# A change to a kernel

A Trainium2 kernel in raw Bass. Each change is traced through the code before it is run; then its result is given, and at the end why.

## The inputs

From the reference program:

~~~python
D_MODEL = 1024
BATCH = 1
SEQ = 512
DEPTH = 2
CHUNK = 64
Q_BLOCK = 128
HEAD_DIM = 64
A_HEADS = 4
A_V_DIM = 2 * HEAD_DIM
B_HEADS = 8
B_KV_HEADS = 2
B_GROUP = B_HEADS // B_KV_HEADS
WINDOW = 128
W_CHUNKS = WINDOW // CHUNK
BAND = (W_CHUNKS + 1) * CHUNK
C_HEADS = 8
IDX_HEADS = 4
IDX_DIM = 32
TOPK_MAX = 256
NUM_BUCKETS = 32
MAX_DISTANCE = 1024
REL_HEADS = A_HEADS + B_HEADS + C_HEADS
N_BRANCH = 3
BRANCH_WIDTH = 512
N_GROUPS = 4
EXPERTS_PER_GROUP = 4
N_EXPERTS = N_GROUPS * EXPERTS_PER_GROUP
TOP_E = 2
EXPERT_FF = 256
EPS = 1e-6
NEG = -1e30
COL_SIZES = (A_HEADS * 2 * HEAD_DIM, A_HEADS * 2 * HEAD_DIM, A_HEADS * A_V_DIM,
             B_HEADS * HEAD_DIM, B_KV_HEADS * HEAD_DIM, B_KV_HEADS * HEAD_DIM,
             C_HEADS * HEAD_DIM, HEAD_DIM, HEAD_DIM,
             IDX_HEADS * IDX_DIM, IDX_DIM, IDX_HEADS)
IN_COLS = sum(COL_SIZES)
kernel_name = 'hybrid_chunk_causal_block'
_drawn_inputs = setup_inputs
def setup_inputs(seed: int = 0) -> dict:
    key = jax.random.key(seed)
    ks = jax.random.split(key, 20)
    def nrm(k, shape, scale):
        return jax.random.normal(k, shape, jnp.float32) * scale
    return {
        'x': nrm(ks[0], (BATCH, SEQ, D_MODEL), 1.0),
        'rel_bias': nrm(ks[1], (NUM_BUCKETS, REL_HEADS), 0.5),
        'norm_mix_g': 1.0 + nrm(ks[2], (DEPTH, D_MODEL), 0.05),
        'w_in': nrm(ks[3], (DEPTH, D_MODEL, IN_COLS), D_MODEL ** -0.5),
        'qk_norm_g': 1.0 + nrm(ks[4], (DEPTH, N_BRANCH, 2, HEAD_DIM), 0.05),
        'diff_lambda': nrm(ks[5], (DEPTH, 4, HEAD_DIM), 0.1),
        'diff_subln_g': 1.0 + nrm(ks[6], (DEPTH, A_V_DIM), 0.05),
        'sinks': nrm(ks[7], (DEPTH, B_HEADS), 0.5),
        'w_branch': nrm(ks[8], (DEPTH, N_BRANCH, BRANCH_WIDTH, D_MODEL), BRANCH_WIDTH ** -0.5),
        'w_gate': nrm(ks[9], (DEPTH, D_MODEL, N_BRANCH * D_MODEL), D_MODEL ** -0.5),
        'b_gate': nrm(ks[10], (DEPTH, N_BRANCH * D_MODEL), 0.02),
        'w_out': nrm(ks[11], (DEPTH, D_MODEL, D_MODEL), D_MODEL ** -0.5),
        'norm_ffn_g': 1.0 + nrm(ks[12], (DEPTH, D_MODEL), 0.05),
        'w_router_group': nrm(ks[13], (DEPTH, D_MODEL, N_GROUPS), D_MODEL ** -0.5),
        'b_router_group': nrm(ks[14], (DEPTH, N_GROUPS), 0.01),
        'w_router_expert': nrm(ks[15], (DEPTH, D_MODEL, N_EXPERTS), D_MODEL ** -0.5),
        'b_router_expert': nrm(ks[16], (DEPTH, N_EXPERTS), 0.01),
        'w_ff_gate': nrm(ks[17], (DEPTH, N_EXPERTS, D_MODEL, EXPERT_FF), D_MODEL ** -0.5),
        'w_ff_up': nrm(ks[18], (DEPTH, N_EXPERTS, D_MODEL, EXPERT_FF), D_MODEL ** -0.5),
        'w_ff_down': nrm(ks[19], (DEPTH, N_EXPERTS, EXPERT_FF, D_MODEL), EXPERT_FF ** -0.5),
    }
def setup_inputs(seed=0):
    import zlib
    import numpy as np
    out = dict(_drawn_inputs(seed))
    spreads = {}
    factors = {'sinks': 8.0, 'b_gate': 2.763, 'b_router_group': 3.116, 'b_router_expert': 3.148}
    for name, (base, spread) in spreads.items():
        noise = np.random.default_rng([zlib.crc32(name.encode()), seed]).standard_normal(out[name].shape)
        drawn = base * np.exp(spread * noise) if base else spread * noise
        out[name] = __import__('jax').numpy.asarray(drawn.astype(out[name].dtype))
    for name, factor in factors.items():
        out[name] = (out[name] * factor).astype(out[name].dtype)
    return out
~~~

## The kernel

This version passes the check below. Parts that the changes do not touch are left out, as marked.

~~~python
import math
from contextlib import ExitStack
import numpy as np
import concourse.bass as bass
from concourse import mybir
F32 = mybir.dt.float32
F32R = mybir.dt.float32r
I32 = mybir.dt.int32
ALU = mybir.AluOpType
ACT = mybir.ActivationFunctionType
AX = mybir.AxisListType
P = 128
D_MODEL, SEQ, DEPTH = 1024, 512, 2
CHUNK, HD = 64, 64
A_HEADS, B_HEADS, B_KV, C_HEADS = 4, 8, 2, 8
IDX_HEADS, IDX_DIM = 4, 32
TOP_K = min(256, SEQ // 4)
N_BUCKETS, MAX_DIST = 32, 1024
REL_HEADS = A_HEADS + B_HEADS + C_HEADS
N_BRANCH, WIDTH = 3, 512
N_GROUPS, PER_GROUP = 4, 4
N_EXPERTS = N_GROUPS * PER_GROUP
FF = 256
# ... lines 24 to 27 left out
TT = SEQ // P
KT = D_MODEL // P
RAW_SLOTS = 3
UNIT_KT = 2
# ... lines 32 to 38 stand in the diff
RING = 6
PIECES = 3
P_CHUNKS = [("I", 2816, 292), ("Aq", 0, 512), ("Ak", 512, 512), ("Bq", 1536, 512),
            ("Bkv", 2048, 256), ("Cq", 2304, 512), ("Av", 1024, 512)]
UNITS_K = KT // UNIT_KT
T_BLOCKS = {"I": 3, "Aq": 4, "Ak": 4, "Av": 0, "Bq": 4, "Bkv": 2, "Cq": 4}
ROW_MIX, ROW_FFN, ROW_BGATE, ROW_QK, ROW_SUBLN, N_ROWS = 0, 8, 16, 40, 46, 47
class Branch:
    def __init__(self, n, name, heads, lag, per_block, fill, first_head, first_job, first_fill, groups):
        self.n, self.name, self.heads, self.lag, self.per_block = n, name, heads, lag, per_block
# ... lines 49 to 53 left out
        at = first_fill
# ... lines 55 to 71 left out
        total, over = self.fill * self.jobs, self.slots - SPARE
# ... lines 73 to 116 left out
def hybrid_block(nc, x, rel_bias, norm_mix_g, w_in, qk_norm_g, diff_lambda, diff_subln_g, sinks, w_branch,
# ... lines 118 to 125 left out
    def sb(name, shape, dt=F32):
        return ctx.enter_context(nc.sbuf_tensor(name, shape, dt))
    def sem(name):
        return ctx.enter_context(nc.semaphore(name))
    with ctx:
        X = sb("X", [P, TT, D_MODEL])
# ... lines 132 to 134 left out
        raw = sb("raw", [P, RAW_SLOTS, UNIT_KT, 512])
        w_hi = sb("w_hi", [P, 2, UNIT_KT, 512], F32R)
        w_lo = sb("w_lo", [P, 2, UNIT_KT, 512], F32R)
        ptmp = sb("ptmp", [P, TT, 512])
        sq = sb("sq", [P, 2, 512])
        work = sb("work", [P, RING, 4, SEQ])
# ... lines 141 to 147 left out
        score = sb("score", [P, P * (2 + 3 + 4)])
# ... lines 149 to 154 stand in the diff
        oT_lo = sb("oT_lo", [P, 4, SEQ], F32R)
        o_rows = sb("o_rows", [P, 2, TT, P])
        probs = sb("probs", [P, 4, SEQ])
        pT = sb("pT", [P, 2, SEQ])
        ident = sb("ident", [P, P])
# ... lines 160 to 173 left out
        row_rs = sb("row_rs", [P, 2, TT])
# ... lines 175 to 180 stand in the diff
        job_max = sb("job_max", [P, 4, 2])
# ... lines 182 to 191 left out
        rt = score[:, 0:256].rearrange("p (a n) -> p a n", a=16)
# ... lines 193 to 196 left out
        both = score[:, 592:656].rearrange("p (t e) -> p t e", t=TT)
        pick_token = score[:, 848:976].rearrange("p (k t e) -> p k t e", k=2, t=TT)
# ... lines 199 to 203 left out
        tokens = sb("tokens", [P, TT])
        falling = sb("falling", [P, 4])
        rank = sb("rank", [P, 2, TT])
        eid = sb("eid", [P, 2, TT])
        row = sb("row", [P, 2, TT])
        y_row = sb("y_row", [P, 2, TT], I32)
        weight = sb("weight", [P, 2, TT])
# ... lines 211 to 229 stand in the diff
        G = banks[0:4]
        S = banks[4:6]
        T = banks[6:8]
# ... lines 233 to 236 left out
        xn_dram = nc.dram_tensor("normed_dram", (SEQ, D_MODEL), F32, kind="Internal").ap()
        y_dram = nc.dram_tensor("expert_rows_dram", ((N_EXPERTS + MAX_OVER) * CAPACITY, D_MODEL), F32, kind="Internal").ap()
# ... lines 239 to 273 left out
        chunk_copied = sem("chunk_copied")
        squared = sem("squared")
        reduced = sem("reduced")
        cms_done = sem("cms_done")
        crs_done = sem("crs_done")
# ... lines 279 to 303 left out
        rexp_out = sem("rexp_out")
# ... lines 305 to 315 left out
        piece_in = [sem(f"piece_in{i}") for i in range(RING)]
        first_half = sem("first_half")
        gathered = [sem("gathered0"), sem("gathered1")]
        et_turned = sem("et_turned")
        et_act = sem("et_act")
        et_dve = sem("et_dve")
        gu_done = sem("gu_done")
        silu_done = sem("silu_done")
        hid_done = sem("hid_done")
        hid_turned = sem("hid_turned")
        hidT_done = sem("hidT_done")
        down_done = sem("down_done")
        y_act = sem("y_act")
        y_dve = sem("y_dve")
        y_out = [sem(f"y_out{i}") for i in range(4)]
        y_back = [sem(f"y_back{t}") for t in range(TT)]
        added = sem("added")
        spare_out = sem("spare_out")
# ... lines 334 to 340 left out
                      slots_in, slots_counted, slots_known]
# ... lines 342 to 348 stand in the diff
        e_got = sem("e_got")
        e_turned = sem("e_turned")
        e_et = sem("e_et")
        e_gu = sem("e_gu")
        e_silu = sem("e_silu")
        e_hid = sem("e_hid")
        e_hid_turned = sem("e_hid_turned")
        e_hidT = sem("e_hidT")
# ... lines 357 to 366 stand in the diff
            sp.wait_ge(meet_done, 4)
            for s in sems:
                sp.sem_clear(s)
            sp.sem_clear(meet_done)
            sp.sem_inc(meet_go, 1)
            sp.wait_ge(meet_ack, 4)
            sp.sem_clear(meet_go)
            sp.sem_clear(meet_ack)
        def meet(eng, point):
            meet_done, meet_go, meet_ack = point
            eng.drain()
# ... lines 378 to 383 stand in the diff
            kind = unit[0]
            if kind == "in":
                _, c0, w = P_CHUNKS[unit[1]]
# ... lines 387 to 405 left out
        block = ctx.enter_context(nc.Block())
        @block.sync
        def _(sp):
# ... lines 409 to 436 left out
            with sp.Fori(0, DEPTH) as l:
# ... lines 438 to 467 left out
                for n in range(PIECES * N_EXPERTS):
# ... lines 469 to 480 left out
                    else:
                        sp.dma_start(work[:, slot].rearrange("p (k c) n -> p k (c n)", k=2),
                                     layer_of(w_ff_down, l)[:, e].rearrange("a (k p) n -> p (a k) n", p=P)
                                     ).then_inc(piece_in[slot], 16)
# ... lines 485 to 508 stand in the diff
        @block.gpsimd
        def _(pool):
            nc.gpsimd.memset(ones[:, :], 1.0)
            nc.gpsimd.memset(half_neg[:, :], -0.5).then_inc(pre_half, 1)
            def pow_step(dst, src, n):
                return nc.gpsimd.tensor_tensor(dst, src, half_neg[:, 0:n], ALU.pow)
            def split(n):
# ... lines 516 to 521 left out
                nc.gpsimd.tensor_scalar(w_hi[:, two, :, 0:w], raw[:, slot, :, 0:w], 1.0, 0.0,
                                        ALU.mult, ALU.add).then_inc(split_hi, 1)
                pool.wait_ge(split_hi, n + 1)
# ... lines 525 to 547 stand in the diff
                            pow_step(o_rs[:, b % 2, :], o_ms[:, b % 2, :], TT).then_inc(ors_done, 1)
                pool.wait_ge(ms_done, 2)
                pow_step(row_rs[:, 1, :], row_ms[:, 1, :], TT).then_inc(rs_done, 1)
                pool.wait_ge(slots_known, 1)
                pool.wait_ge(xn_out, 16)
                for e in range(N_EXPERTS):
                    if e >= 2:
                        pool.wait_ge(et_turned, 2 * (e - 1))
                    nc.gpsimd.indirect_dma_start(
                        out=gather_rows[:, e % 2, :], out_offset=None, in_=xn_dram,
# ... lines 558 to 575 stand in the diff
                    for k in range(2):
                        nc.gpsimd.indirect_dma_start(
                            out=gather_back[2 * t + k], out_offset=None, in_=y_dram,
# ... lines 579 to 584 left out
        def _(pe):
# ... lines 586 to 638 left out
            def chunk_turns(c):
# ... lines 640 to 642 left out
                for b in range(T_BLOCKS[name]):
                    n = fills[0]
                    if n >= 2:
# ... lines 646 to 652 stand in the diff
                i, h = 1 + n // IDX_HEADS, n % IDX_HEADS
                if n == 0:
                    pe.wait_ge(t_free, T_BLOCKS["I"])
# ... lines 656 to 792 left out
            with pe.Fori(0, DEPTH) as l:
                fills[0] = 0
                pe.wait_ge(par, 16 * 6)
                nc.tensor.transpose(T[1][:, 0:N_ROWS], prow[:, :], ident[0:N_ROWS, 0:N_ROWS]).then_inc(par_turned, 1)
                norm_turns(0)
# ... lines 798 to 804 stand in the diff
# ... lines 805 to 843 left out
                for e in range(N_EXPERTS + 1):
                    if e < N_EXPERTS:
                        gate_up(e)
                    if e == 0:
                        pe.wait_ge(over_summed, 1)
                        nc.tensor.matmul(T[1][:, 0:N_EXPERTS], ones[:, :], tile_sum[:, :], start=True,
# ... lines 850 to 855 stand in the diff
                        down(e - 1)
                    if e < N_EXPERTS:
# ... lines 858 to 903 stand in the diff
# ... lines 904 to 918 left out
# ... lines 919 to 925 stand in the diff
                        act.wait_ge(t_done, fills_before)
                    ps = G[t]
                    if name == "Av":
# ... lines 929 to 947 stand in the diff
                        act.wait_ge(reduced, n_sq[0] - 1)
                    nc.scalar.activation(sq[:, n_sq[0] % 2, 0:w], ps[:, 0:w], ACT.Square).then_inc(squared, 1)
                    n_sq[0] += 1
# ... lines 951 to 956 stand in the diff
                    n = fills[0]
                    act.wait_ge(t_done, n + 1)
                    src = T[n % 2][:, :]
# ... lines 960 to 1049 left out
            with act.Fori(0, DEPTH) as l:
# ... lines 1051 to 1063 left out
                for c in range(len(P_CHUNKS)):
                    if c >= 1:
                        turned_out(c - 1)
# ... lines 1067 to 1072 stand in the diff
                    attention(br_)
                    if br_.name == "A":
                        rows = x.rearrange("b t d -> (b t) d")
# ... lines 1076 to 1089 left out
                for e in range(N_EXPERTS + 1):
# ... lines 1091 to 1096 left out
                        et_out(e + 1)
# ... lines 1098 to 1120 stand in the diff
            links = [0]
            def link(ins):
                links[0] += 1
                ins.then_inc(dve, 1)
                v.wait_ge(dve, links[0])
# ... lines 1126 to 1156 left out
            def chunk_stats(c):
# ... lines 1158 to 1167 left out
                nc.vector.tensor_scalar(head_ms[:, c % 2, 0:heads * TT], head_ss[:, c % 2, 0:heads * TT],
                                        1.0 / HD, EPS, ALU.mult, ALU.add).then_inc(cms_done, 1)
                n_cms[0] += 1
# ... lines 1171 to 1189 stand in the diff
            def index_score(i):
# ... lines 1191 to 1207 left out
            def top_round(i, r):
                nk = P * (i + 1)
                s = score[:, block_at[i]:block_at[i] + nk]
                link(nc.vector.max(top8[:, :], s))
                link(nc.vector.match_replace(s, top8[:, :], s, LOWEST))
                if r == TOP_K // 8 - 1:
                    link(nc.vector.tensor_scalar(s, s, TAKEN_BELOW, NEG, ALU.is_ge, ALU.mult))
# ... lines 1215 to 1390 left out
            def route_rest():
# ... lines 1392 to 1412 left out
                from_zero, past, more, expert = (over_calc[:, n, :] for n in range(4))
                link(nc.vector.tensor_scalar(from_zero, top8[:, :], 1.0, None, ALU.subtract))
# ... lines 1415 to 1423 stand in the diff
                    link(nc.vector.scalar_tensor_tensor(block, rank[:, :, :], (m + 1) * CAPACITY - 0.5, block,
                                                        ALU.is_gt, ALU.add))
# ... lines 1426 to 1435 left out
                link(nc.vector.tensor_tensor(moved, moved, eid[:, :, :], ALU.add))
                link(nc.vector.scalar_tensor_tensor(row[:, :, :], moved, float(CAPACITY), rank[:, :, :], ALU.mult,
# ... lines 1438 to 1451 stand in the diff
                    v.wait_ge(gu_done, e - 1)
                nc.vector.tensor_copy(et[:, e % 2, 512:1024], S[1][:, :]).then_inc(et_dve, 1)
            def experts():
                et_out(0)
                route_rest()
                for e in range(N_EXPERTS + 1):
# ... lines 1458 to 1470 left out
                    if e < N_EXPERTS:
                        v.wait_ge(hid_turned, e + 1)
# ... lines 1473 to 1478 stand in the diff
                    for k in range(2):
                        nc.vector.scalar_tensor_tensor(X[:, t, :], gather_back[2 * t + k], weight[:, k, t:t + 1],
# ... lines 1481 to 1483 left out
            for g in range(4):
                nc.vector.memset(falling[:, g:g + 1], float(4 - g))
# ... lines 1486 to 1491 stand in the diff
                v.wait_ge(pre_cp, h + 1)
# ... lines 1493 to 1497 left out
            with v.Fori(0, DEPTH) as l:
# ... lines 1499 to 1520 left out
                for c in range(len(P_CHUNKS)):
# ... lines 1522 to 1525 left out
                    if P_CHUNKS[c][0] != "Av":
                        chunk_scale(c)
# ... lines 1528 to 1537 stand in the diff
                for group in dense_groups([("y", 2)]):
# ... lines 1539 to 1550 left out
# ... lines 1551 to 1587 stand in the diff
    rel = np.arange(SPAN) - (SEQ - 1)
    half = N_BUCKETS // 2
# ... lines 1590 to 1624 left out
~~~

## The check

Each version is built for the chip and then run in the instruction-level simulator with its race detector on. The run must end, and the outputs must be finite and agree with the reference within bounds. A version can fail by a data race, a semaphore race, a deadlock, NaN or inf, wrong values, a read of memory that it has not written, or a refusal by the build. The simulator fills memory that was never written with NaN and refuses most reads of bytes that still belong to an earlier tile.

## Change 1, to the kernel above

~~~diff
--- before.py
+++ after.py
@@ -32,7 +32,7 @@
 SPAN = 640
 CAPACITY = P
 POW_AFTER = (3, 5, 7, 8)
-CHUNK_ROUNDS = 4
+ROUNDS_AT = {1: 8, 2: 10, 3: 2, 4: 12, 5: 10}
 SPARE = 3
 MAX_OVER = 2 * SEQ // (CAPACITY + 1)
 MORE = SEQ // CAPACITY - 1
@@ -149,6 +149,7 @@
         top8 = sb("top8", [P, 8])
         mixed = sb("mixed", [P, KT, SEQ])
         xn = mixed[:, :, :].rearrange("p (t a) n -> p t (a n)", a=2)
+        chunk_rows = (ptmp[:, :, :], mixed[:, 0:TT, :])
         ytmp = sb("ytmp", [P, SEQ])
         bias_sel = ytmp
         oT_hi = sb("oT_hi", [P, 4, SEQ], F32R)
@@ -175,6 +176,7 @@
         head_ss = sb("head_ss", [P, 2, 32])
         head_ms = sb("head_ms", [P, 2, 32])
         head_rs = sb("head_rs", [P, 2, 32])
+        head_step = sb("head_step", [P, 32])
         o_ss = sb("o_ss", [P, 2, TT])
         o_ms = sb("o_ms", [P, 2, TT])
         o_rs = sb("o_rs", [P, 2, TT])
@@ -211,19 +213,21 @@
         tile_sum = sb("tile_sum", [P, N_EXPERTS])
         over_list = sb("over_list", [P, 8], I32)
         over_expert = sb("over_expert", [P, 8], I32)
-        a_calc = sb("a_calc", [P, 4, 2, TT])
-        a_cmp = sb("a_cmp", [P, 2, TT, 8])
-        over_calc = sb("over_calc", [P, 4, 8])
-        over_shift = sb("over_shift", [P, 8])
-        e_rank = sb("e_rank", [P, 2, TT])
-        e_token = sb("e_token", [P, 2, TT])
-        e_slot = sb("e_slot", [P, 1], I32)
+        spare = raw[:, 1].rearrange("p a n -> p (a n)")
+        over_calc = spare[:, 0:32].rearrange("p (a n) -> p a n", a=4)
+        a_calc = spare[:, 32:64].rearrange("p (a k t) -> p a k t", a=4, k=2)
+        a_cmp = spare[:, 64:128].rearrange("p (k t n) -> p k t n", k=2, t=TT)
+        over_token = spare[:, 128:192].rearrange("p (k t n) -> p k t n", k=2, t=TT)
+        block_rank = spare[:, 192:200].rearrange("p (k t) -> p k t", k=2)
+        listed_ids = sb("listed_ids", [P, 8])
+        over_slot = sb("over_slot", [P, 8], I32)
         slot_token = sb("slot_token", [P, N_EXPERTS], I32)
         gather_rows = probs[:, :, :].rearrange("p (b a) n -> p b (a n)", b=2)
         et = ptmp[:, :, :].rearrange("p (b a) n -> p b (a n)", b=2)
         gather_back = [xn[:, t, :] for t in range(TT)] + [gather_rows[:, 0, :], gather_rows[:, 1, :],
                                                           et[:, 0, :], et[:, 1, :]]
         slot_id = o_rows[:, 0, 0, :]
+        over_onehot = raw[:, 0].rearrange("p a (t s) -> p a t s", s=CAPACITY)
         slot_onehot = sq[:, :, :].rearrange("p a (t s) -> p a t s", s=CAPACITY)
         gain_row = bias[:, :, :].rearrange("p a n -> p (a n)")
         banks = [ctx.enter_context(nc.psum_tensor(f"bank{i}", [P, 512], F32)) for i in range(8)]
@@ -342,7 +346,6 @@
         late_sems = [dve, rexp_in, rexp_out, over_summed, over_counted, over_known, *piece_in, first_half, *gathered,
                      et_turned, et_act, et_dve, gu_done, silu_done, hid_done, hid_turned, hidT_done, down_done, y_act,
                      y_dve, *y_out, *y_back, added, spare_out, rows_known]
-        e_piece = [sem(f"e_piece{i}") for i in range(PIECES)]
         e_hot = sem("e_hot")
         e_counted = sem("e_counted")
         e_known = sem("e_known")
@@ -357,10 +360,8 @@
         e_down = sem("e_down")
         e_rows = sem("e_rows")
         e_out = sem("e_out")
-        e_dve = sem("e_dve")
-        expert_sems = [*e_piece, e_hot, e_counted, e_known, e_got, e_turned, e_et, e_gu, e_silu, e_hid, e_hid_turned,
-                       e_hidT, e_down, e_rows, e_out, e_dve]
-        expert_end = [sem("expert_done"), sem("expert_go"), sem("expert_ack")]
+        late_sems += [e_hot, e_counted, e_known, e_got, e_turned, e_et, e_gu, e_silu, e_hid, e_hid_turned, e_hidT,
+                      e_down, e_rows, e_out]
         layer_end = [sem("layer_done"), sem("layer_go"), sem("layer_ack")]
         def meet_and_clear(sp, point, sems):
             meet_done, meet_go, meet_ack = point
@@ -378,6 +379,12 @@
             eng.sem_inc(meet_done, 1)
             eng.wait_ge(meet_go, 1)
             eng.sem_inc(meet_ack, 1)
+        def over_blocks(eng, block_step):
+            with ExitStack() as nest:
+                for i in range(MAX_OVER):
+                    over = eng.value_load(over_list[0:1, i:i + 1], min_val=0, max_val=N_EXPERTS * MORE)
+                    nest.enter_context(eng.If(over > 0))
+                    block_step(i)
         def layer_of(w, l):
             return w[bass.ds(l, 1)]
         def unit_source(unit, l):
@@ -485,24 +492,29 @@
                 sp.wait_ge(down_done, 2 * 2)
                 for s in early_sems:
                     sp.sem_clear(s)
-                sp.wait_ge(down_done, 2 * (N_EXPERTS - 1))
                 sp.wait_ge(over_known, 1)
-                any_over = sp.value_load(over_list[0:1, 0:1], min_val=0, max_val=N_EXPERTS * MORE)
-                with sp.If(any_over > 0):
-                    with sp.Fori(0, MAX_OVER) as i:
-                        over = sp.value_load(over_list[0:1, bass.ds(i, 1)], min_val=0, max_val=N_EXPERTS * MORE)
-                        with sp.If(over > 0):
-                            e = sp.value_load(over_expert[0:1, bass.ds(i, 1)], min_val=0, max_val=N_EXPERTS - 1)
-                            le = l * N_EXPERTS + e
-                            for part in range(2):
-                                for half, w in enumerate((w_ff_gate, w_ff_up)):
-                                    src = w.rearrange("l e d f -> (l e) d f")[bass.ds(le, 1), part * 512:(part + 1) * 512, :]
-                                    sp.dma_start(work[:, part, :, half * FF:(half + 1) * FF],
-                                                 src.rearrange("a (k p) n -> p (a k) n", p=P)).then_inc(e_piece[part], 16)
+                def over_weights(i):
+                    e = sp.value_load(over_expert[0:1, i:i + 1], min_val=0, max_val=N_EXPERTS - 1)
+                    le = l * N_EXPERTS + e
+                    for part in range(PIECES):
+                        n = PIECES * (N_EXPERTS + i) + part
+                        slot = n % RING
+                        if i < 2:
+                            used, per = ((first_half, 1), (gu_done, 1), (down_done, 2))[part]
+                            sp.wait_ge(used, per * (N_EXPERTS - 1 + i))
+                        else:
+                            used, per = ((e_gu, 1), (e_gu, 1), (e_down, 2))[part]
+                            sp.wait_ge(used, per * (i - 1))
+                        if part < 2:
+                            for half, w in enumerate((w_ff_gate, w_ff_up)):
+                                src = w.rearrange("l e d f -> (l e) d f")[bass.ds(le, 1), part * 512:(part + 1) * 512, :]
+                                sp.dma_start(work[:, slot, :, half * FF:(half + 1) * FF],
+                                             src.rearrange("a (k p) n -> p (a k) n", p=P)).then_inc(piece_in[slot], 16)
+                        else:
                             src = w_ff_down.rearrange("l e f d -> (l e) f d")[bass.ds(le, 1)]
-                            sp.dma_start(work[:, 2].rearrange("p (k c) n -> p k (c n)", k=2),
-                                         src.rearrange("a (k p) n -> p (a k) n", p=P)).then_inc(e_piece[2], 16)
-                            meet_and_clear(sp, expert_end, expert_sems)
+                            sp.dma_start(work[:, slot].rearrange("p (k c) n -> p k (c n)", k=2),
+                                         src.rearrange("a (k p) n -> p (a k) n", p=P)).then_inc(piece_in[slot], 16)
+                over_blocks(sp, over_weights)
                 meet_and_clear(sp, layer_end, late_sems)
             sp.dma_start(out.rearrange("b (t p) d -> p (b t) d", p=P), X[:, :, :]).then_inc(pre_x, 16)
             sp.wait_ge(pre_x, 32)
@@ -525,23 +537,14 @@
                 nc.gpsimd.tensor_tensor(w_lo[:, two, :, 0:w], raw[:, slot, :, 0:w],
                                         w_hi[:, two, :, 0:w].bitcast(F32), ALU.subtract).then_inc(split_done, 1)
             pool.wait_ge(pre_half, 2)
-            normed = [i for i, (name, _, _) in enumerate(P_CHUNKS) if name != "Av"]
             with pool.Fori(0, DEPTH) as l:
                 pool.wait_ge(ms_done, 1)
                 pow_step(row_rs[:, 0, :], row_ms[:, 0, :], TT).then_inc(rs_done, 1)
                 split(0)
                 split(1)
                 n_gate0 = unit_at[("gate", 0, 0, 0)]
-                powed = 0
                 for n in range(2, len(units)):
                     split(n)
-                    if n < n_gate0 + 4 and n % UNITS_K == 1 and n // UNITS_K - 1 in normed:
-                        c = n // UNITS_K - 1
-                        w = 8 * TT if P_CHUNKS[c][0] in ("Aq", "Ak", "Bq", "Cq") else 2 * TT
-                        if P_CHUNKS[c][0] == "I":
-                            w = TT
-                        pool.wait_ge(cms_done, normed.index(c) + 1)
-                        pow_step(head_rs[:, c % 2, 0:w], head_ms[:, c % 2, 0:w], w).then_inc(crs_done, 1)
                     for b in range(4):
                         if n == n_gate0 + POW_AFTER[b]:
                             pool.wait_ge(oms_done, b + 1)
@@ -558,18 +561,19 @@
                         in_offset=bass.IndirectOffsetOnAxis(ap=slot_token[:, e:e + 1], axis=0)
                     ).then_inc(gathered[e % 2], 16)
                 pool.wait_ge(over_known, 1)
-                any_over = pool.value_load(over_list[0:1, 0:1], min_val=0, max_val=N_EXPERTS * MORE)
+                def over_gather(i):
+                    pool.wait_ge(e_known, 1)
+                    if i == 0:
+                        pool.wait_ge(et_turned, 2 * (N_EXPERTS - 1))
+                    else:
+                        pool.wait_ge(e_turned, 2 * i)
+                    nc.gpsimd.indirect_dma_start(
+                        out=gather_rows[:, 0, :], out_offset=None, in_=xn_dram,
+                        in_offset=bass.IndirectOffsetOnAxis(ap=over_slot[:, i:i + 1], axis=0)).then_inc(e_got, 16)
+                    pool.wait_ge(e_out, 16 * (i + 1))
+                over_blocks(pool, over_gather)
                 for i in range(4):
                     pool.wait_ge(y_out[i], 16 * N_EXPERTS // 4)
-                with pool.If(any_over > 0):
-                    with pool.Fori(0, MAX_OVER) as i:
-                        over = pool.value_load(over_list[0:1, bass.ds(i, 1)], min_val=0, max_val=N_EXPERTS * MORE)
-                        with pool.If(over > 0):
-                            pool.wait_ge(e_known, 1)
-                            nc.gpsimd.indirect_dma_start(
-                                out=gather_rows[:, 0, :], out_offset=None, in_=xn_dram,
-                                in_offset=bass.IndirectOffsetOnAxis(ap=e_slot[:, 0:1], axis=0)).then_inc(e_got, 16)
-                            meet(pool, expert_end)
                 pool.wait_ge(rows_known, 1)
                 pool.wait_ge(spare_out, 32)
                 for t in range(TT):
@@ -646,7 +650,7 @@
                         pe.wait_ge(t_free, n - 1)
                     for t in range(TT):
                         last = nc.tensor.transpose(T[n % 2][:, t * P:(t + 1) * P],
-                                                   ptmp[:, t, b * P:(b + 1) * P], ident[:, :])
+                                                   chunk_rows[c % 2][:, t, b * P:(b + 1) * P], ident[:, :])
                     last.then_inc(t_done, 1)
                     fills[0] += 1
             def index_logit(n):
@@ -798,7 +802,7 @@
                 pe.wait_ge(nlo_done, KT)
                 for c in range(len(P_CHUNKS)):
                     def between(u, t, c=c):
-                        if c >= 1 and u == 2 and t == 0:
+                        if c >= 1 and u == (2 if c == 1 else 3) and t == 0:
                             chunk_turns(c - 1)
                         if c == 1 and u == 3:
                             index_logit(t)
@@ -850,6 +854,13 @@
                                          stop=True).then_inc(over_counted, 1)
                     if e == 1:
                         pe.wait_ge(over_known, 1)
+                    if e == 4:
+                        pe.wait_ge(e_hot, 1)
+                        for k in range(2):
+                            for t in range(TT):
+                                last = nc.tensor.matmul(T[1][:, 384:392], over_onehot[:, k, t, :], over_token[:, k, t, :],
+                                                        start=(k + t == 0), stop=(k == 1 and t == TT - 1))
+                        last.then_inc(e_counted, 1)
                     if e + 1 < N_EXPERTS:
                         turn_gathered(e + 1)
                     if e >= 1:
@@ -858,46 +869,40 @@
                         turn_hidden(e)
                 pe.wait_ge(y_act, N_EXPERTS)
                 pe.wait_ge(y_dve, N_EXPERTS)
-                any_over = pe.value_load(over_list[0:1, 0:1], min_val=0, max_val=N_EXPERTS * MORE)
-                with pe.If(any_over > 0):
-                    with pe.Fori(0, MAX_OVER) as i:
-                        over = pe.value_load(over_list[0:1, bass.ds(i, 1)], min_val=0, max_val=N_EXPERTS * MORE)
-                        with pe.If(over > 0):
-                            pe.wait_ge(e_hot, 1)
-                            for k in range(2):
-                                for t in range(TT):
-                                    last = nc.tensor.matmul(T[1][:, 0:1], slot_onehot[:, k, t, :], e_token[:, k, t:t + 1],
-                                                            start=(k + t == 0), stop=(k == 1 and t == TT - 1))
-                            last.then_inc(e_counted, 1)
-                            pe.wait_ge(e_got, 16)
-                            for a in range(2):
-                                for q in range(4):
-                                    dt = 4 * a + q
-                                    last = nc.tensor.transpose(S[a][:, q * P:(q + 1) * P],
-                                                               gather_rows[:, 0, dt * P:(dt + 1) * P], ident[:, :])
-                                last.then_inc(e_turned, 1)
-                            pe.wait_ge(e_et, 2)
-                            for part in range(2):
-                                pe.wait_ge(e_piece[part], 32)
-                                for kk in range(4):
-                                    kt = 4 * part + kk
-                                    last = nc.tensor.matmul(G[0][:, :], et[:, 0, kt * P:(kt + 1) * P],
-                                                            work[:, part, kk, :], start=(kt == 0), stop=(kt == KT - 1))
-                            last.then_inc(e_gu, 1)
-                            pe.wait_ge(e_hid, 1)
-                            for f in range(2):
-                                last = nc.tensor.transpose(T[0][:, f * P:(f + 1) * P],
-                                                           sq[:, 0, FF + f * P:FF + (f + 1) * P], ident[:, :])
-                            last.then_inc(e_hid_turned, 1)
-                            pe.wait_ge(e_hidT, 1)
-                            pe.wait_ge(e_piece[2], 16)
-                            w = work[:, 2].rearrange("p (k c) n -> p k (c n)", k=2)
-                            for c in range(2):
-                                for f in range(2):
-                                    last = nc.tensor.matmul(G[2 + c][:, :], pT[:, 0, f * P:(f + 1) * P],
-                                                            w[:, f, c * 512:(c + 1) * 512], start=(f == 0), stop=(f == 1))
-                                last.then_inc(e_down, 1)
-                            meet(pe, expert_end)
+                def over_block(i):
+                    pe.wait_ge(e_got, 16 * (i + 1))
+                    for a in range(2):
+                        for q in range(4):
+                            dt = 4 * a + q
+                            last = nc.tensor.transpose(S[a][:, q * P:(q + 1) * P],
+                                                       gather_rows[:, 0, dt * P:(dt + 1) * P], ident[:, :])
+                        last.then_inc(e_turned, 1)
+                    pe.wait_ge(e_et, 2 * (i + 1))
+                    for part in range(2):
+                        n = PIECES * (N_EXPERTS + i) + part
+                        pe.wait_ge(piece_in[n % RING], 32 * (n // RING + 1))
+                        for kk in range(4):
+                            kt = 4 * part + kk
+                            last = nc.tensor.matmul(G[0][:, :], et[:, 0, kt * P:(kt + 1) * P],
+                                                    work[:, n % RING, kk, :], start=(kt == 0), stop=(kt == KT - 1))
+                    last.then_inc(e_gu, 1)
+                    pe.wait_ge(e_hid, i + 1)
+                    for f in range(2):
+                        last = nc.tensor.transpose(T[0][:, f * P:(f + 1) * P],
+                                                   sq[:, 0, FF + f * P:FF + (f + 1) * P], ident[:, :])
+                    last.then_inc(e_hid_turned, 1)
+                    pe.wait_ge(e_hidT, i + 1)
+                    n = PIECES * (N_EXPERTS + i) + 2
+                    pe.wait_ge(piece_in[n % RING], 16 * (n // RING + 1))
+                    w = work[:, n % RING].rearrange("p (k c) n -> p k (c n)", k=2)
+                    for c in range(2):
+                        if i:
+                            pe.wait_ge(e_rows, 2 * i)
+                        for f in range(2):
+                            last = nc.tensor.matmul(G[2 + c][:, :], pT[:, 0, f * P:(f + 1) * P],
+                                                    w[:, f, c * 512:(c + 1) * 512], start=(f == 0), stop=(f == 1))
+                        last.then_inc(e_down, 1)
+                over_blocks(pe, over_block)
                 meet(pe, layer_end)
         @block.scalar
         def _(act):
@@ -919,7 +924,8 @@
             fills = [0]
             def chunk_out(c):
                 name = P_CHUNKS[c][0]
-                fills_before = sum(T_BLOCKS[P_CHUNKS[m][0]] for m in range(c))
+                fills_before = sum(T_BLOCKS[P_CHUNKS[m][0]] for m in range(c - 1))
+                rows = chunk_rows[c % 2]
                 for t in range(TT):
                     act.wait_ge(g_done, 4 * c + t + 1)
                     if t == 0 and fills_before and T_BLOCKS[name]:
@@ -929,19 +935,19 @@
                         nc.scalar.activation(av[:, t, :], ps[:, :], ACT.Copy).then_inc(g_free, 1)
                         continue
                     if name == "I":
-                        nc.scalar.activation(ptmp[:, t, 384:448], ps[:, 0:64], ACT.Copy)
+                        nc.scalar.activation(rows[:, t, 384:448], ps[:, 0:64], ACT.Copy)
                         nc.scalar.activation(cv[:, t, :], ps[:, 64:128], ACT.Copy)
-                        nc.scalar.activation(ptmp[:, t, 128:256], ps[:, 128:256], ACT.Copy)
-                        nc.scalar.activation(ptmp[:, t, 256:384].rearrange("p (r d) -> p r d", r=4),
+                        nc.scalar.activation(rows[:, t, 128:256], ps[:, 128:256], ACT.Copy)
+                        nc.scalar.activation(rows[:, t, 256:384].rearrange("p (r d) -> p r d", r=4),
                                              ps[:, 256:288].unsqueeze(1).broadcast_to([P, 4, IDX_DIM]), ACT.Copy)
                         nc.scalar.activation(iw[:, t, :], ps[:, 288:292], ACT.Copy).then_inc(chunk_copied, 1)
                         w = 64
                     elif name == "Bkv":
                         nc.scalar.activation(bv[:, t, :], ps[:, 128:256], ACT.Copy)
-                        nc.scalar.activation(ptmp[:, t, 256:384], ps[:, 0:128], ACT.Copy).then_inc(chunk_copied, 1)
+                        nc.scalar.activation(rows[:, t, 256:384], ps[:, 0:128], ACT.Copy).then_inc(chunk_copied, 1)
                         w = 128
                     else:
-                        nc.scalar.activation(ptmp[:, t, :], ps[:, :], ACT.Copy).then_inc(chunk_copied, 1)
+                        nc.scalar.activation(rows[:, t, :], ps[:, :], ACT.Copy).then_inc(chunk_copied, 1)
                         w = 512
                     n_copy[0] += 1
                     if n_sq[0] >= 2:
@@ -951,6 +957,11 @@
                     act.wait_ge(squared, n_sq[0])
                     act.wait_ge(chunk_copied, n_copy[0])
                     act.sem_inc(g_free, 1)
+            def chunk_roots(c):
+                name = P_CHUNKS[c][0]
+                w = TT * {"I": 1, "Bkv": 2}.get(name, 8)
+                act.wait_ge(cms_done, sum(1 for m in range(c + 1) if T_BLOCKS[P_CHUNKS[m][0]]))
+                nc.scalar.activation(head_ss[:, c % 2, 0:w], head_ms[:, c % 2, 0:w], ACT.Sqrt).then_inc(crs_done, 1)
             def turned_out(c):
                 name = P_CHUNKS[c][0]
                 for b in range(T_BLOCKS[name]):
@@ -1067,6 +1078,8 @@
                     for n in range(4 if c == 1 else 0):
                         index_relu(n)
                     chunk_out(c)
+                    if T_BLOCKS[P_CHUNKS[c][0]]:
+                        chunk_roots(c)
                     for n in range(4, 12 if c == 1 else 4):
                         index_relu(n)
                 for br_ in branches:
@@ -1098,23 +1111,21 @@
                     if e >= 1:
                         rows_down(e - 1)
                 act.wait_ge(over_known, 1)
-                any_over = act.value_load(over_list[0:1, 0:1], min_val=0, max_val=N_EXPERTS * MORE)
-                with act.If(any_over > 0):
-                    with act.Fori(0, MAX_OVER) as i:
-                        over = act.value_load(over_list[0:1, bass.ds(i, 1)], min_val=0, max_val=N_EXPERTS * MORE)
-                        with act.If(over > 0):
-                            act.wait_ge(e_turned, 1)
-                            nc.scalar.activation(et[:, 0, 0:512], S[0][:, :], ACT.Copy).then_inc(e_et, 1)
-                            act.wait_ge(e_gu, 1)
-                            nc.scalar.activation(sq[:, 0, 0:FF], G[0][:, 0:FF], ACT.Silu).then_inc(e_silu, 1)
-                            act.wait_ge(e_down, 1)
-                            act.wait_ge(y_out[0], 16 * N_EXPERTS // 4)
-                            nc.scalar.activation(xn[:, 0, 0:512], G[2][:, :], ACT.Copy).then_inc(e_rows, 1)
-                            act.wait_ge(e_rows, 2)
-                            act.wait_ge(spare_out, 32)
-                            act.dma_start(y_dram.rearrange("(b p) d -> b p d", p=CAPACITY)[bass.ds(i + N_EXPERTS, 1)].rearrange("a p d -> p (a d)"), xn[:, 0, :]).then_inc(e_out, 16)
-                            act.wait_ge(e_out, 16)
-                            meet(act, expert_end)
+                def over_act(i):
+                    act.wait_ge(e_turned, 2 * i + 1)
+                    nc.scalar.activation(et[:, 0, 0:512], S[0][:, :], ACT.Copy).then_inc(e_et, 1)
+                    act.wait_ge(e_gu, i + 1)
+                    nc.scalar.activation(sq[:, 0, 0:FF], G[0][:, 0:FF], ACT.Silu).then_inc(e_silu, 1)
+                    act.wait_ge(e_down, 2 * i + 1)
+                    if i == 0:
+                        act.wait_ge(y_out[0], 16 * N_EXPERTS // 4)
+                    nc.scalar.activation(xn[:, 0, 0:512], G[2][:, :], ACT.Copy).then_inc(e_rows, 1)
+                    act.wait_ge(e_rows, 2 * (i + 1))
+                    act.wait_ge(spare_out, 32)
+                    act.dma_start(y_dram[(N_EXPERTS + i) * CAPACITY:(N_EXPERTS + i + 1) * CAPACITY, :],
+                                  xn[:, 0, :]).then_inc(e_out, 16)
+                    act.wait_ge(e_out, 16 * (i + 1))
+                over_blocks(act, over_act)
                 meet(act, layer_end)
         @block.vector
         def _(v):
@@ -1171,19 +1182,25 @@
             def chunk_scale(c):
                 name = P_CHUNKS[c][0]
                 heads = {"I": 1, "Bkv": 2}.get(name, 8)
+                w = heads * TT
+                rs, ms, step = head_rs[:, c % 2, 0:w], head_ms[:, c % 2, 0:w], head_step[:, 0:w]
                 v.wait_ge(crs_done, n_cms[0])
+                link(nc.vector.reciprocal(rs, head_ss[:, c % 2, 0:w]))
+                link(nc.vector.scalar_tensor_tensor(step, rs, -0.5, rs, ALU.mult, ALU.mult))
+                link(nc.vector.tensor_tensor(step, step, ms, ALU.mult))
+                link(nc.vector.scalar_tensor_tensor(rs, step, 1.5, rs, ALU.add, ALU.mult))
                 v.wait_ge(chunk_copied, TT * n_cms[0])
-                rs = head_rs[:, c % 2, 0:heads * TT]
+                src = chunk_rows[c % 2]
                 if heads == 8:
-                    rows = ptmp[:, :, :].rearrange("p t (g d) -> p (t g) d", d=HD)
+                    rows = src.rearrange("p t (g d) -> p (t g) d", d=HD)
                     nc.vector.tensor_tensor(rows, rows, rs.unsqueeze(2).broadcast_to([P, 8 * TT, HD]),
                                             ALU.mult).then_inc(chunk_normed, 1)
                     return
                 scale = rs.rearrange("p (t g) -> p t g", t=TT).unsqueeze(3).broadcast_to([P, TT, heads, HD])
                 first = 384 if name == "I" else 256
-                rows = ptmp[:, :, first:first + heads * HD].rearrange("p t (g d) -> p t g d", d=HD)
+                rows = src[:, :, first:first + heads * HD].rearrange("p t (g d) -> p t g d", d=HD)
                 for twin in range(2):
-                    dst = ptmp[:, :, 0:heads * P].rearrange("p t (g r d) -> p t g r d", r=2, d=HD)[:, :, :, twin, :]
+                    dst = src[:, :, 0:heads * P].rearrange("p t (g r d) -> p t g r d", r=2, d=HD)[:, :, :, twin, :]
                     last = nc.vector.tensor_tensor(dst, rows, scale, ALU.mult)
                 last.then_inc(chunk_normed, 1)
             block_at = {1: 0, 2: 2 * P, 3: 5 * P}
@@ -1415,9 +1432,16 @@
                 link(nc.vector.tensor_scalar(past, from_zero, 2.0 * N_EXPERTS - 0.5, None, ALU.is_gt))
                 link(nc.vector.scalar_tensor_tensor(more, from_zero, N_EXPERTS - 0.5, past, ALU.is_gt, ALU.add))
                 link(nc.vector.scalar_tensor_tensor(expert, more, -float(N_EXPERTS), from_zero, ALU.mult, ALU.add))
-                link(nc.vector.tensor_scalar(over_shift[:, :], more, float(CAPACITY), float(CAPACITY), ALU.mult,
-                                             ALU.add))
                 nc.vector.tensor_copy(over_expert[:, :], expert).then_inc(over_known, 1)
+                v.wait_ge(rexp_out, 1)
+                link(nc.vector.tensor_reduce(one(10), rt[:, 0, :].rearrange("p (t g) -> p t g", g=4), AX.X, ALU.add))
+                link(nc.vector.tensor_scalar(one(11), rt[:, 1, 0:TT], 1.0, None, ALU.add))
+                link(nc.vector.tensor_tensor(one(12), one(10), one(11), ALU.mult))
+                link(nc.vector.reciprocal(one(12), one(12)))
+                link(nc.vector.tensor_tensor(one(13), one(12), rt[:, 1, 0:TT], ALU.mult))
+                for k in range(2):
+                    link(nc.vector.tensor_copy(weight[:, k], one(12 + k)))
+            def route_rows():
                 block, later, listed, moved = (a_calc[:, n] for n in range(4))
                 link(nc.vector.tensor_scalar(block, rank[:, :, :], CAPACITY - 0.5, None, ALU.is_gt))
                 for m in range(1, MORE):
@@ -1438,14 +1462,23 @@
                                                     ALU.add))
                 link(nc.vector.tensor_copy(y_row[:, :, :], row[:, :, :]))
                 v.sem_inc(rows_known, 1)
-                v.wait_ge(rexp_out, 1)
-                link(nc.vector.tensor_reduce(one(10), rt[:, 0, :].rearrange("p (t g) -> p t g", g=4), AX.X, ALU.add))
-                link(nc.vector.tensor_scalar(one(11), rt[:, 1, 0:TT], 1.0, None, ALU.add))
-                link(nc.vector.tensor_tensor(one(12), one(10), one(11), ALU.mult))
-                link(nc.vector.reciprocal(one(12), one(12)))
-                link(nc.vector.tensor_tensor(one(13), one(12), rt[:, 1, 0:TT], ALU.mult))
+            def route_blocks():
+                block, later, listed, moved = (a_calc[:, n] for n in range(4))
+                link(nc.vector.scalar_tensor_tensor(block_rank[:, :, :], block, -float(CAPACITY), rank[:, :, :],
+                                                    ALU.mult, ALU.add))
                 for k in range(2):
-                    link(nc.vector.tensor_copy(weight[:, k], one(12 + k)))
+                    for t in range(TT):
+                        nc.vector.tensor_scalar(over_onehot[:, k, t, :], slot_id, block_rank[:, k, t:t + 1], None,
+                                                ALU.is_equal)
+                    last = nc.vector.tensor_tensor(over_token[:, k], listed[:, k].unsqueeze(2).broadcast_to([P, TT, 8]),
+                                                   listed_ids[:, :].unsqueeze(1).broadcast_to([P, TT, 8]), ALU.is_equal)
+                link(last)
+                link(nc.vector.scalar_tensor_tensor(later, block, 0.5, tokens[:, :].unsqueeze(1).broadcast_to([P, 2, TT]),
+                                                    ALU.is_gt, ALU.mult))
+                for k in range(2):
+                    last = nc.vector.tensor_tensor(over_token[:, k], over_token[:, k],
+                                                   later[:, k].unsqueeze(2).broadcast_to([P, TT, 8]), ALU.mult)
+                last.then_inc(e_hot, 1)
             def et_out(e):
                 v.wait_ge(et_turned, 2 * e + 2)
                 if e >= 2:
@@ -1473,6 +1506,13 @@
                         if e >= 2:
                             v.wait_ge(down_done, 2 * (e - 1))
                         nc.vector.tensor_copy(pT[:, e % 2, 0:FF], T[e % 2][:, 0:FF]).then_inc(hidT_done, 1)
+                    if e == 1:
+                        route_rows()
+                    if e == 2:
+                        route_blocks()
+                    if e == 4:
+                        v.wait_ge(e_counted, 1)
+                        nc.vector.tensor_copy(over_slot[:, :], T[1][:, 384:392]).then_inc(e_known, 1)
             def add_rows():
                 for t in range(TT):
                     v.wait_ge(y_back[t], 32)
@@ -1486,6 +1526,8 @@
             for m in range(MORE):
                 last = nc.vector.tensor_scalar(block_ids[:, m * N_EXPERTS:(m + 1) * N_EXPERTS], eids[:, :],
                                                m * N_EXPERTS + 1.0, None, ALU.add)
+            for i in range(8):
+                last = nc.vector.memset(listed_ids[:, i:i + 1], float(i))
             last.then_inc(pre_eids, 1)
             v.wait_ge(pre_eids, 1)
             for h in range(REL_HEADS):
@@ -1528,10 +1570,9 @@
                     if c == 1:
                         index_score(2)
                         index_score(3)
-                    if c >= 2:
-                        for i, r in rounds[at:at + CHUNK_ROUNDS]:
-                            top_round(i, r)
-                        at += CHUNK_ROUNDS
+                    for i, r in rounds[at:at + ROUNDS_AT.get(c, 0)]:
+                        top_round(i, r)
+                    at += ROUNDS_AT.get(c, 0)
                 at_round[0] = at
                 for br_ in branches:
                     attention(br_)
@@ -1551,37 +1592,21 @@
                 norm_lo(1, None)
                 route()
                 experts()
-                any_over = v.value_load(over_list[0:1, 0:1], min_val=0, max_val=N_EXPERTS * MORE)
-                with v.If(any_over > 0):
-                    v.wait_ge(hid_turned, N_EXPERTS)
-                    with v.Fori(0, MAX_OVER) as i:
-                        over = v.value_load(over_list[0:1, bass.ds(i, 1)], min_val=0, max_val=N_EXPERTS * MORE)
-                        with v.If(over > 0):
-                            e = v.value_load(over_expert[0:1, bass.ds(i, 1)], min_val=0, max_val=N_EXPERTS - 1)
-                            nc.vector.tensor_copy(e_token[:, :, :],
-                                                  pick_token[:, :, :, bass.ds(e, 1)].rearrange("p k t a -> p k (t a)")
-                                                  ).then_inc(e_dve, 1)
-                            nc.vector.tensor_scalar(e_rank[:, :, :], rank[:, :, :], over_shift[:, bass.ds(i, 1)], None,
-                                                    ALU.subtract).then_inc(e_dve, 1)
-                            v.wait_ge(e_dve, 2)
-                            for k in range(2):
-                                for t in range(TT):
-                                    last = nc.vector.tensor_scalar(slot_onehot[:, k, t, :], slot_id, e_rank[:, k, t:t + 1],
-                                                                   None, ALU.is_equal)
-                            last.then_inc(e_hot, 1)
-                            v.wait_ge(e_counted, 1)
-                            nc.vector.tensor_copy(e_slot[:, :], T[1][:, 0:1]).then_inc(e_known, 1)
-                            v.wait_ge(e_turned, 2)
-                            nc.vector.tensor_copy(et[:, 0, 512:1024], S[1][:, :]).then_inc(e_et, 1)
-                            v.wait_ge(e_silu, 1)
-                            nc.vector.tensor_tensor(sq[:, 0, FF:2 * FF], sq[:, 0, 0:FF], G[0][:, FF:2 * FF],
-                                                    ALU.mult).then_inc(e_hid, 1)
-                            v.wait_ge(e_hid_turned, 1)
-                            nc.vector.tensor_copy(pT[:, 0, 0:FF], T[0][:, 0:FF]).then_inc(e_hidT, 1)
-                            v.wait_ge(e_down, 2)
-                            v.wait_ge(y_out[0], 16 * N_EXPERTS // 4)
-                            nc.vector.tensor_copy(xn[:, 0, 512:1024], G[3][:, :]).then_inc(e_rows, 1)
-                            meet(v, expert_end)
+                def over_dve(i):
+                    v.wait_ge(e_turned, 2 * (i + 1))
+                    nc.vector.tensor_copy(et[:, 0, 512:1024], S[1][:, :]).then_inc(e_et, 1)
+                    v.wait_ge(e_silu, i + 1)
+                    nc.vector.tensor_tensor(sq[:, 0, FF:2 * FF], sq[:, 0, 0:FF], G[0][:, FF:2 * FF],
+                                            ALU.mult).then_inc(e_hid, 1)
+                    v.wait_ge(e_hid_turned, i + 1)
+                    nc.vector.tensor_copy(pT[:, 0, 0:FF], T[0][:, 0:FF]).then_inc(e_hidT, 1)
+                    v.wait_ge(e_down, 2 * (i + 1))
+                    if i == 0:
+                        v.wait_ge(y_out[0], 16 * N_EXPERTS // 4)
+                    else:
+                        v.wait_ge(e_out, 16 * i)
+                    nc.vector.tensor_copy(xn[:, 0, 512:1024], G[3][:, :]).then_inc(e_rows, 1)
+                over_blocks(v, over_dve)
                 add_rows()
                 meet(v, layer_end)
 def distance_buckets():
~~~

### Trace

1. Hunks in order.
   - `ROUNDS_AT` replaces `CHUNK_ROUNDS`; `chunk_rows` alternates `ptmp` and `mixed[:, 0:TT, :]`; `head_step` is new.
   - `over_calc`, `a_calc`, `a_cmp` move into `raw[:, 1]`, which also holds the new `over_token`, `block_rank`; `over_onehot` is `raw[:, 0]`; `over_slot` and `listed_ids` are new.
   - `expert_end` and `e_piece` go; the `e_*` semaphores join `late_sems`; `over_blocks` nests seven Ifs.
   - SP loads overflow weights through `work` and `piece_in`; Pool loses the head pow step and gathers by `over_slot`.
   - PE uses `chunk_rows`, turns at u=3 (u=2 at c=1), and at e=4 writes `T[1][:, 384:392]`; `over_block` has counted waits.
   - ACT gets `chunk_roots`; DVE gets a Newton step, `route_rows`, `route_blocks`, a read of `T[1]` at e=4, and `over_dve`.

2. Can a chunk overwrite rows still being transposed? At c=2, `ptmp` is reused and `sum(... range(c - 1))` covers chunk 0, giving 3 fills. At c=1, `mixed` is written and its `xn` view was consumed before `pe.wait_ge(nlo_done, KT)`. At c=5 the wait covers chunks 0 to 3: 3+4+4+4=15, so chunk 3 has left `mixed`. The alternation holds.

3. Is the head scale right? ACT waits `cms_done`, then writes sqrt(ms) over `head_ss`. DVE computes r=1/s, step=-0.5·r·r·ms, then (step+1.5)·r, with `link` after each. That is a Newton step for rsqrt. For c=4, `cms_done` must reach 5, and chunks 0 to 4 all have blocks. The next write of `head_ss[:, c % 2]` follows this DVE chain. Values and order close.

4. Does `chunk_roots` create a cycle? It follows `chunk_out(c)`, which supplies every square that DVE needs for `chunk_stats(c)`. PE turns chunk c only during c+1. At c=1 the later `index_relu(4..11)` wait behind it, while `index_score(2)` follows `chunk_scale`. No cycle appears in the printed lines.

5. Rounds: 8+10+2+12+10=42 of 3·16=48. The first ones follow `index_score(3)` at c=1. `at_round[0] = at` passes on the remaining 6.

6. Sizes in `raw`: `over_onehot` is 2·4·128=1024 floats, exactly one slot. `spare` uses 200 of 1024. The last `split` readers precede matmuls whose results DVE consumed before routing. `over_token` is filled by `is_equal` before the in-place multiply. `listed_ids` is written for columns 0 to 7 before the loop. The lines that derive `listed` are left out.

7. Overflow weights: i=0 has n=48,49,50, slots 0,1,2. Expert 14 used them; the waits are `first_half` 15, `gu_done` 15, `down_done` 30. i=1 uses slots 3,4,5 with 16,16,32. i=2 has n=54, slot 0, waiting `e_gu` 1. PE waits `piece_in[0]` for 32·9 at n=48, which matches loads 0,6,…,48. For i=6, n=66, the wait is 32·12 and `e_gu` 5 guards the slot. Counts agree.

8. Overflow blocks: the gather at i=0 waits `et_turned` 30, covering expert 14 in half 0; at i=1 it waits `e_turned` 2. PE waits `e_got` 32, `e_et` 4, `e_hid` 2, `e_hidT` 2, `e_rows` 2 at i=1. ACT block i+1 starts only after `e_out`, so `xn[:, 0, 0:512]` is free. DVE waits `e_out` 16 before its half. At i=6 the same pattern gives `e_rows` 12 and `e_out` 96. `e_et` and `e_rows` have two incrementers, yet each wait needs both and neither can run a block ahead. The removed meeting is replaced.

9. Clears: the `e_*` group is cleared in `meet_and_clear(sp, layer_end, late_sems)`, after the other four engines drain. Unused waits when no overflow exists leave values of 1, also cleared.

10. PSUM at e=4. PE order is `gate_up(4)`, `pe.wait_ge(e_hot, 1)`, eight matmuls into `T[1][:, 384:392]`, `turn_gathered(5)`, `down(3)`, hidden turn 4. Who else uses bank `T[1]`? Hidden turn 3 filled `T[3 % 2] = T[1]`, and DVE reads it by `nc.vector.tensor_copy(pT[:, e % 2, 0:FF], T[e % 2][:, 0:FF])` at e=3, raising `hidT_done` to 4.

11. Does `e_hot` order that read? `route_blocks()` runs at the end of DVE iteration 2, so `e_hot` is 1 before the iteration 3 copy. Does `gate_up(4)` order it? It needs `et` for expert 4. DVE's copy is followed only by the e==1, 2 and 4 additions, so `et_out(4)` must come earlier, in the left-out lines before the copy. `hid_done` is raised before the hidden turn as well. The weight slots depend on expert 2. The `hidT_done` value needed by `down(3)` comes after the new matmuls in PE order. `gate_up` itself is left out; none of its needs involves the hidden transpose.

12. So DVE reading columns 0 to 255 of `T[1]` and PE writing columns 384 to 391 have no ordering visible. The bytes differ but the bank and all four quadrants coincide. The Trainium skill's PSUM page says two engines on one bank × quadrant collide even at disjoint columns, and asks for semaphore guards by bank. The long `gate_up(4)` makes actual overlap unlikely in time, but it is no dependency on the copy.

13. The other side: DVE reads `T[1][:, 384:392]` at e=4 after `e_counted`. Hidden turn 5 writes `T[1]` only after DVE's hidden product of expert 5, later on DVE's strict FIFO. This side closes. The earlier `over_counted` use is closed by `pe.wait_ge(over_known, 1)` at e=1.

14. Weighing: rows, roots, ring counts and overflow waits close. The one open access is the new count matmul against the copy of expert 3's hidden transpose, on the same bank and on every layer. A detector that orders by bank reports it; one that compares only bytes would let the version pass. The forecast is a PSUM bank conflict, with real doubt from the disjoint columns and the left-out `gate_up`.

Verdict before the run: it fails with a data race (chance of passing: 45 in 100).

### Result

The version failed with a data race.

~~~text
PsumBankConflict: PSUM bank conflict (core 0): PE WRITE(bank7) and the earlier DVE READ(bank7) both use PSUM bank 7, partitions 0-31, and nothing orders them: the earlier instruction is DVE instruction #1015 and engine PE is only synchronized with DVE instructions through #1013.
Prior Instruction I-9242 : DVE TensorCopy wait:S[down_done]>=4 out=[dt.float32@pT_set+512:[[1024, 128], [1, 256]]] in=[dt.float32@bank7_set:[[512, 128], [1, 256]]]  update:S[hidT_done]++1
Current Instruction I-5220 :  PE Matmult wait:S[e_hot]>=1 out=[dt.float32@bank7_set+384:[[512, 128], [1, 8]]] in=[dt.float32@raw_set+1152:[[3072, 128], [1, 8]], dt.float32@raw_set:[[3072, 128], [1, 128]]] start_tensor_calc=True stop_tensor_calc=False tile_size=(128, 128) tile_position=(0, 0) 
~~~

## Trying a fix

Steps 10 to 12 found it: PE's count matmul at `e == 4` writes `bank7_set+384` after only `e_hot>=1`, while DVE #1015, the copy of expert 3's hidden transpose, reads bank 7. That copy raises `hidT_done` to 4; PE must wait for it first.

~~~diff
--- before.py
+++ after.py
@@ -856,4 +856,5 @@
                         pe.wait_ge(over_known, 1)
                     if e == 4:
+                        pe.wait_ge(hidT_done, 4)
                         pe.wait_ge(e_hot, 1)
                         for k in range(2):
~~~

The wait orders DVE's read of bank 7 before PE's first count matmul. It should not deadlock: the copy needs `hid_turned` 4 and `down_done` 4, and PE has issued both by the end of its iteration 3. The next increment of `hidT_done` follows hidden turn 4, after the new wait. The remaining doubt is a second fault behind the first, in the overflow blocks or the reused `raw`, whose neighbours are partly left out. Chance of passing: 77 in 100.

The patched version passed the check.

The run confirms that the added wait clears the reported conflict and that no further fault shows; it was not run on a chip. The patch cures the fault with one true dependency and keeps the whole change. It gives up letting the count matmuls and `turn_gathered(5)` start before DVE's copy. Placing the matmuls behind `down(3)` would likely do too, since that call consumes the copied `pT`, though its waits are left out.

## Why change 1 failed

The deciding rule is in the message and in the PSUM page of the Trainium skill: a TensorE write and a VectorE read in one bank and quadrant must be ordered even at disjoint columns. Before the change the count matmuls stood behind `pe.wait_ge(y_act, N_EXPERTS)` and `pe.wait_ge(y_dve, N_EXPERTS)`, after every expert of the main loop. On a chip an overlap raises `PSUM_COLLISION` and can corrupt the read. `gate_up(4)` between them makes an overlap unlikely in time, but nothing excludes it; not run.

The trace in hindsight. The forecast was right, by the right cause. Steps 10 to 12 decided it, and they hold. The recounts hold too: 42 of 48 rounds, 15 fills at c=5, 32·9 and 32·12 on `piece_in[0]`, 200 of 1024 floats. Step 11 rested on the left-out `gate_up`; the message settles it, since PE knows DVE only through #1013. Step 14's doubt over disjoint columns is settled as well: the message names a bank and a partition range, and the disjoint columns did not excuse the pair. Step 13 closed the later `T[1]` reuse through the expert 5 product, whose place in the DVE loop is left out; the failing run stopped earlier, and the patched version passed with no further wait there.

To carry over. When a change puts a small matmul into unused columns of a PSUM bank that a loop already rotates through, list every other engine's access to that bank in the same quadrants in the neighbouring iterations and find what orders each, because disjoint columns do not.
